# A change to a kernel

A Trainium2 kernel in raw Bass. Each change is traced through the code before it is run; then its result is given, and at the end why.

## The inputs

From the reference program:

~~~python
D_MODEL = 1024
BATCH = 1
SEQ = 1024
DEPTH = 1
DEC_BATCH = 8
DEC_SEQ = 8
PAST_LEN = 1024
PAGE_SIZE = 128
HEAD_DIM = 64
SSD_HEADS = 8
SSD_WIDTH = SSD_HEADS * HEAD_DIM
SSD_GROUPS = 2
SSD_HPG = SSD_HEADS // SSD_GROUPS
D_STATE = 128
CONV_WIDTH = 4
CONV_CH = SSD_WIDTH + 2 * SSD_GROUPS * D_STATE
SSD_CHUNK = 256
DT_MIN = 0.001
DT_MAX = 0.1
ATT_HEADS = 8
ATT_WIDTH = ATT_HEADS * HEAD_DIM
KV_HEADS = 2
GQA_GROUP = ATT_HEADS // KV_HEADS
KV_WIDTH = KV_HEADS * HEAD_DIM
CMP_BLOCK = 32
SEL_BLOCK = 64
TOP_N = 16
N_LOCAL_BLOCKS = 2
WINDOW = 512
QUERY_BLOCK = 128
N_BRANCH = 3
ROT_DIM = HEAD_DIM // 4
ROPE_THETA = 500000.0
MIX_WIDTH = SSD_WIDTH + ATT_WIDTH
COL_SIZES = (SSD_WIDTH, CONV_CH, SSD_HEADS, ATT_WIDTH, 2 * KV_WIDTH, 2 * KV_WIDTH, 2 * KV_WIDTH, N_BRANCH * ATT_HEADS, ATT_WIDTH)
IN_COLS = SSD_WIDTH + CONV_CH + SSD_HEADS + ATT_WIDTH + 6 * KV_WIDTH + N_BRANCH * ATT_HEADS + ATT_WIDTH
EPS = 1e-6
kernel_name = 'hybrid_ssd_nsa_adaln_step'
~~~

The reference program's inputs, by name, type and shape:

~~~text
x_prompt: float32 [1, 1024, 1024]
x_sample: float32 [8, 8, 1024]
cache_cmp_kv: float32 [1, 80, 128, 2, 2, 64]
cache_slc_kv: float32 [1, 80, 128, 2, 2, 64]
state_win_kv: float32 [1, 8, 512, 2, 2, 64]
state_conv: float32 [1, 8, 3, 1024]
state_ssm: float32 [1, 8, 8, 64, 128]
page_table: int32 [8, 8]
c_prompt: float32 [1, 1024]
c_sample: float32 [8, 1024]
w_ada: float32 [1, 1024, 3072]
b_ada: float32 [1, 3072]
norm_g: float32 [1, 1024]
w_in: float32 [1, 1024, 3360]
conv_w: float32 [1, 4, 1024]
conv_b: float32 [1, 1024]
dt_bias: float32 [1, 8]
a_log: float32 [1, 8]
d_skip: float32 [1, 8]
ssd_norm_g: float32 [1, 512]
att_norm_g: float32 [1, 512]
w_out: float32 [1, 1024, 1024]
final_g: float32 [1024]
~~~

## The kernel

This version passes the check below. Parts that the changes do not touch are left out, as marked.

~~~python
import numpy as np
import concourse.bass as bass
from concourse import mybir
from contextlib import ExitStack
F32 = mybir.dt.float32
F32R = mybir.dt.float32r
BF16 = mybir.dt.bfloat16
I32 = mybir.dt.int32
U32 = mybir.dt.uint32
ALU = mybir.AluOpType
ACT = mybir.ActivationFunctionType
AX = mybir.AxisListType
DM = 1024
SEQ = 1024
NB, NT = 8, 8
SR = NB * NT
PAST, PAGE = 1024, 128
NPG = PAST // PAGE
NPOOL = 80
RUN = 8
HD = 64
SH, SG = 8, 2
SW = SH * HD
DS = 128
CW = 4
CCH = SW + 2 * SG * DS
AH, KVH = 8, 2
GQ = AH // KVH
KVW = KVH * HD
CB, SB = 32, 64
WIN = 512
ROT = HD // 4
HR = ROT // 2
THETA = 500000.0
NBR = 3
EPS = 1e-6
NEG = -1.0e30
P = 128
KT8 = DM // P
TT = SEQ // P
NCB = SEQ // CB
TOK = SEQ + SR
C_ZS = 0
C_X = C_ZS + SW
C_DT = C_X + CCH
C_Q = C_DT + SH
C_KC = C_Q + AH * HD
C_KS = C_KC + 2 * KVW
C_KW = C_KS + 2 * KVW
C_G = C_KW + 2 * KVW
C_ZA = C_G + NBR * AH
# ... lines 52 to 106 left out
def build_layer(nc, A, O, where, ncols, gate_dram, out_dram):
    ctx = ExitStack()
    with ctx:
        base = {}
        def sb(name, cols, dt=F32):
            base[name] = nc.sbuf_base
            return ctx.enter_context(nc.sbuf_tensor(name, [P, cols], dt))
        def sem(name):
            return ctx.enter_context(nc.semaphore(name))
        consts = sb("consts", ncols)
        hT = sb("hT", KT8 * TOK)
        W = sb("W", 2 * KT8 * 512)
        U = sb("U", 8 * TOK)
        Y = sb("Y", 9 * 512)
        Q = sb("Q", 9 * 512)
# ... lines 122 to 126 left out
        T = sb("T", 6144)
# ... lines 128 to 133 left out
        Vbd = sb("Vbd", KVH * GQ * HD)
# ... lines 135 to 138 left out
        PS = ctx.enter_context(nc.psum_tensor("PS", [P, 8 * 512], F32))
        def const(name):
            a, n = where[name]
            return consts[:, a:a + n]
# ... lines 143 to 147 left out
        def sm(n):
            a = take[0]
            take[0] += n
            assert take[0] <= 1760
            return small[:, a:a + n]
# ... lines 153 to 184 left out
        def bank(n, a=0, b=512):
            return PS[:, n * 512 + a:n * 512 + b]
        def rows(i):
            return P if i < TT else SR
# ... lines 189 to 194 left out
        s_blocksum = sem('blocksum')
        s_cT = sem('cT')
        s_cTp = sem('cTp')
        s_c_in = sem('c_in')
        s_chunk_done = sem('chunk_done')
        s_chunk_ready = sem('chunk_ready')
        s_cbm = sem('cbm')
        s_cm_zeroed = sem('cm_zeroed')
        s_cmasked = sem('cmasked')
        s_cmp_in = sem('cmp_in')
        s_cmp_values = sem('cmp_values')
        s_consts_in = sem('consts_in')
        s_conv = sem('conv')
        s_conv_silu = sem('conv_silu')
        s_conv_stored = sem('conv_stored')
        s_copied = sem('copied')
        s_csil = sem('csil')
        s_cs_ready = sem('cs_ready')
        s_cs_sums = sem('cs_sums')
# ... lines 214 to 225 left out
        s_empty_dve = sem('empty_dve')
        s_eps = sem('eps')
        s_exp = sem('exp')
        s_fill = sem('fill')
        s_final = sem('final')
        s_froot = sem('froot')
# ... lines 232 to 302 left out
        s_values = sem('values')
# ... lines 304 to 321 left out
        s_z_out = sem('z_out')
# ... lines 323 to 329 left out
        GROUPS = [[(0, 256, w_ada[:, n * 256:(n + 1) * 256]), (256, 512, w_ada[:, DM + n * 256:DM + (n + 1) * 256])] for n in range(4)]
# ... lines 331 to 340 left out
        SLOT = (0, 1, 0, 1, None, 1, 0, 1, 0, 0, 0, 1, 0)
# ... lines 342 to 345 left out
        def arrived(eng, g):
            eng.wait_ge(wload[SLOT[g]], 16 * sum(len(GROUPS[n]) for n in range(g + 1) if SLOT[n] == SLOT[g]))
        stores = {}
        def store(eng, dst, src, signal=s_stored, **kw):
            stores[signal.name] = (signal, stores.get(signal.name, (signal, 0))[1] + 16)
            eng.dma_start(dst, src, **kw).then_inc(signal, 16)
# ... lines 352 to 368 left out
        UCOLS, SAMPLE_CUT = (512, 288, 512), (256, 128, 256)
        raw = [T[:, 3328 + 1115 * n:3328 + 1115 * (n + 1)] for n in range(2)]
        raw_s = [r[:, SEQ + 3:].rearrange("p (b t) -> p b t", t=NT + 3) for r in raw]
        XA, XB = 363, 726
        X_PARTS = [((2 * n, 0, XA), (2 * n + 1, XA, XB - XA), (4 + n, XB, TOK - XB)) for n in range(2)]
# ... lines 374 to 395 left out
        NAT = (0, 1, 2, 3, 4, 6, 5, 7)
        STATE_BANK = (7, 4, 1, 2, 3, 0, 5, 6)
# ... lines 398 to 404 left out
        PP = T[:, 1024:2816]
        PPs, PPw, PPc = PP[:, 0:1088], PP[:, 1088:1664], PP[:, 1664:1792]
        PTs = T[:, 2816:4864].rearrange("p (n r) -> p n r", r=P)
        QS = OTb[:, :].rearrange("p (b h t) -> p b h t", b=NB, h=AH)
# ... lines 409 to 411 left out
        Pb = [T[:, n * 1024:(n + 1) * 1024] for n in range(4)]
        QD = [T[:, 5120 - 1024 * n:6144 - 1024 * n].rearrange("p (h t) -> p h t", h=AH) for n in range(2)]
        KT = {"s": KTs, "w": KTw}
        KXW_AT = [[0, 320], [256, 512]]
        KXW = [hT3[:, j, 0:512] for j in range(2)]
        def keys_on(half, k, i, kv, lo, n):
            rows = HALF[half]
            if kv == half:
                return KT[k][rows, lo:lo + n]
            if k == "s":
                return KTx[rows, lo:lo + n]
            j = i // 6
            return KXW[j][rows, lo - KXW_AT[j][half]:lo - KXW_AT[j][half] + n]
        PT = [hT3[:, n, 0:512] for n in range(2, KT8)] + [W[:, 2048 + n * 512:2560 + n * 512] for n in range(4)]
        NPT = len(PT)
        OT = OTb[:, :]
# ... lines 428 to 431 left out
        Z_AHEAD, Z_AMID = [[9, 10], [12], [14], [16]], [11, 13, 15, 17]
        def z_tile(u):
            return u if u <= TT else (u - 1) % 9
        def z_bank(u):
            return 4 if u < 9 else 6 if u == 10 else 7
# ... lines 437 to 440 left out
        HALF = [slice(HD * n, HD * n + HD) for n in range(2)]
        HEADS = {1: [g + GQ * k for g in range(GQ) for k in range(KVH)], 4: [0, 1, 4, 5, 2, 3, 6, 7], 8: list(range(AH))}
        HEADS[2] = HEADS[1]
        UNITS, BUNDLES = [], []
# ... lines 445 to 452 left out
        def keys(u):
            i, k, _, nh = UNITS[u]
            if k == "c":
                return 0, 2, 2 * P
            a = 0 if k == "s" else max(0, i - WIN // P)
            return a, i + 1 - a, 1024 // nh
        def score_parts(u):
            i, k, h, nh = UNITS[u]
            a, n, step = keys(u)
            if nh > 1:
                return [[(HEADS[nh][h + m], a * P, n * P, m * step) for m in range(x * nh // 2, (x + 1) * nh // 2)] for x in range(2)]
            cut = n * P // 2
            return [[(HEADS[nh][h], a * P, cut, 512 - cut)], [(HEADS[nh][h], a * P + cut, cut, 512)]]
        def has_edge(u):
            return UNITS[u][1] == "w" and UNITS[u][0] >= WIN // P
        def scores(u):
            i, k, h, nh = UNITS[u]
            a, n, step = keys(u)
            at = u % 2 * 1024 + (0 if nh > 1 else 512 - n * P // 2)
            return PS[:, at:at + nh * step].rearrange("p (h s) -> p h s", h=nh)[:, :, 0:n * P] if nh > 1 else PS[:, at:at + n * P].unsqueeze(1)
        def blocks(bundle):
            us = BUNDLES[bundle]
            _, k, h0, nh = UNITS[us[0]]
            _, n, step = keys(us[0])
            if k == "c":
                return [(None, 0, 0, [(us[0], 0), (us[0], P)])]
            slots = range(h0, h0 + nh * len(us))
            out = []
            for t in range(n):
                for kv in range(KVH):
                    mine = [s for s in slots if HEADS[nh][s] // GQ == kv]
                    out.append((kv, t, HEADS[nh][mine[0]], [(us[(s - h0) // nh], (s - h0) % nh * step + t * P) for s in mine]))
            return out
        TGROUPS, OF_BUNDLE = [], []
        for m in range(len(BUNDLES)):
            bl, first = blocks(m), len(TGROUPS)
            per = 4 // len(bl[0][3])
            TGROUPS += [(m, bl[x:x + per]) for x in range(0, len(bl), per)]
            OF_BUNDLE.append(range(first, len(TGROUPS)))
        def ends_branch(g):
            m = TGROUPS[g][0]
            u = BUNDLES[m][-1]
            return g == OF_BUNDLE[m][-1] and UNITS[u][2] + UNITS[u][3] == AH
        CGROUPS = [g for g, (m, _) in enumerate(TGROUPS) if UNITS[BUNDLES[m][0]][1] == "c"]
        def last_turn(u):
            return FILLS["T", OF_BUNDLE[next(m for m, us in enumerate(BUNDLES) if u in us)][-1]][0] + 1
        MIX = [TT] + list(range(TT))
        OUTPUT = ("GATE", "SCALE", "TURN", "OUT", "RES", "SQUARE", "ROOT", "FINAL")
        NAMES = {"q": "QT", "z": "SAMPLE", "s": "S", "d": "MASK", "x": "SOFTMAX", "t": "T", "p": "EMPTY", "v": "V", "k": "BACK", "c": "COPY", "m": "SUM",
                 "g": "GATE", "a": "SCALE", "u": "TURN", "o": "OUT", "r": "RES", "n": "SQUARE", "h": "ROOT", "f": "FINAL"}
        ORDER = (
            "qqssddxdsxttspvxpxtmqspvttspvdxtptcpsxzptdspxkdvdvdtptscxptpdvtxssdgmdtppxakvvvvustdtcpvvxpvxvtpkscodtptxsptpdtv"
            "tppxsmqtdovopovxgokssdttdpvvvxxpovvvtatscpdpstxkovvptdptstptdopvxvpvvvxvcrussdtrtpnotxdppoxqossdtdptxpottvptxrps"
            "sdtptdmxpotoptsgvvxavpdvpvvvvxktspsduotxtdopptxscsdtpdtvvvxvvvxpvrvsspdttppodtpxxkotpqssdtcpottxvdpptoxtpmkssndp"
            "ttpdvxvxvfvpvssdttdpvxvvvvvvxgsprsttdxdoapxoptpctsspudottpxdvvvspxdtptpxotpkssttddpvvvvpvvvvxvxsstptrcpdndotxxkv"
# ... lines 508 to 511 left out
            "pttpvvvvpvvcorkoogooaruoofoonrohooofrnhf")
        STEPS, seen = [], {}
        for letter in ORDER:
            m = seen[letter] = seen.get(letter, -1) + 1
            STEPS.append((NAMES[letter], {"o": m // 8, "r": m // 2, "h": TT - 1 + m}.get(letter, m)))
        AGAIN, times = [], {}
        for step in STEPS:
            AGAIN.append(times.get(step, 0))
            times[step] = AGAIN[-1] + 1
        FILLS, OWNER, EMPTIED = {}, [], []
        for what, u in STEPS:
            for _ in range({"QT": 1, "T": 1, "BACK": 1, "TURN": 2}.get(what, 0)):
                FILLS.setdefault((what, u), []).append(len(OWNER))
                OWNER.append("dve" if what in ("BACK", "QT") or (what != "TURN" and len(OWNER) % 2) or (what == "TURN" and len(FILLS[what, u]) > 1)
                             else "act")
                EMPTIED.append(OWNER.count(OWNER[-1]))
        def emptying(what, u):
            return FILLS["T", u] if what == "EMPTY" else FILLS.get((what, u), []) if what != "T" else []
        def turn_parts(what, u, n):
            b = bank(4 + emptying(what, u)[n] % 2)
            if what == "TURN":
                return [(mixT(MIX[u], n), b[:, 0:4 * rows(MIX[u])])]
            cols = P * sum(len(bl[3]) for bl in TGROUPS[u][1])
            return [(PT[u % NPT][:, 0:cols], b[:, 0:cols])]
        def q_bank(u):
            return bank(4 + FILLS["QT", u][0] % 2) if u else bank(6)
        xre = [hT3[:, 2 * n:2 * n + 2, 512:1024] for n in range(2)]
        res = [hT3[:, 4 + 2 * n:6 + 2 * n, 512:1024] for n in range(2)]
        gate_p, fin_g = W[:, 0:DM], W[:, DM:2 * DM]
        gate_s = [hst[0:SR, :], cmpm[0:SR, :]]
        def mixT(u, n):
            return (Y3, Q3)[n][:, u, 0:4 * rows(u)]
        ssq, fss, eps2 = st[:, 260:278], st[:, 280:289], st[:, 289:290]
        wo = U[:, 0:8192].rearrange("p (k c) -> p k c", k=8)
        smp = U[0:SR, 0:1536].rearrange("p (h n d) -> p h n d", h=AH, n=NBR)
        def heads(ap, r=P):
            return ap[0:r].rearrange("p (h d) -> p h d", d=HD)
        def over_d(ap, r=P):
            return ap[0:r].unsqueeze(2).broadcast_to([r, SH, HD])
        chains = {"dve": 0, "act": 0, "pool": 0}
        def after(eng, key, chain, ins):
            chains[key] += 1
            ins.then_inc(chain, 1)
            eng.wait_ge(chain, chains[key])
        block = ctx.enter_context(nc.Block())
        @block.gpsimd
        def _(pool):
# ... lines 559 to 612 left out
            for i in range(TT + 1):
# ... lines 614 to 644 left out
                nc.gpsimd.tensor_tensor(heads(xw[n], r), heads(xdt[n], r), over_d(to_end[i], r), ALU.mult).then_inc(s_xw, 1)
            pool.wait_ge(s_z_out, 9)
            pool.wait_ge(s_sums_exp, 3)
            pool.wait_ge(s_nat_in, 16 * NB)
# ... lines 649 to 651 left out
            def load_window(p):
                for b in range(2):
                    pool.dma_start(pgw[:, b], A["state_win_kv"][0][2 * p + b].rearrange("(j t) a h d -> t j (a h d)", t=P)).then_inc(s_window, 16)
            def load_runs(p):
                for b in range(2):
                    c = 2 + 2 * p + b
                    pool.indirect_dma_start(pgs[:, b].rearrange("p t c -> p (t c)"), None, cache_runs,
                                            bass.IndirectOffsetOnAxis(ap=idx[:, c:c + 1].bitcast(U32), axis=0)).then_inc(s_pages[b], 16)
# ... lines 660 to 682 left out
        def _(act):
            def alink(ins):
                after(act, "act", s_act_chain, ins)
            act.wait_ge(s_c_in, 32)
            act.activation(Y[0:9, 1024:2048], Y[0:9, 0:1024], ACT.Silu).then_inc(s_csil, 1)
            def mean_square(i):
                act.wait_ge(xin[i], 16)
                x = U[:, i * DM:(i + 1) * DM] if i < TT else xs_in
                if i:
                    act.wait_ge(s_squares, i)
                act.activation(Y[0:rows(i), 3328:4352], x, ACT.Square, accum_out=ss[0:rows(i), i:i + 1]).then_inc(s_squares, 1)
            def hidden(ct, half, b):
                act.activation(hT3[:, ct, half * 512:half * 512 + 512], bank(b), ACT.Identity,
                               scale=s1T[:, ct, 0:1], bias=shT[:, ct, 0:1]).then_inc(s_hT_act, 1)
# ... lines 697 to 748 left out
            def z_silu(u):
                s, i = u // 9, z_tile(u)
                r = rows(i)
                act.wait_ge(s_z_out, u + 1)
                if u == 0:
                    act.wait_ge(s_tailT, 1)
# ... lines 755 to 769 left out
            def z_square(u):
                r = rows(u)
                act.wait_ge(s_zmul, u + 1)
                act.activation(zt[u % 2][0:r], Y3[0:r, u, :], ACT.Square, accum_out=ssq[0:r, 2 * u:2 * u + 1]).then_inc(s_ysq, 1)
# ... lines 774 to 799 left out
            for i in range(TT - 1):
# ... lines 801 to 804 left out
                z_silu(i + 2)
            for n, b in enumerate(NAT[0:6]):
                act.wait_ge(s_natT, n + 1)
                if n == 0:
                    act.wait_ge(s_chunk_done, TT)
                act.activation(hTs[:, b, :], bank(b), ACT.Copy).then_inc(s_hTs_act, 1)
            act.wait_ge(s_z_out, 9)
            for b in range(4, NB):
                for c in range(4):
                    act.activation(nat[:, b, c, :], nat_in[:, b, c, :], ACT.Identity, scale=edec[:, c, b:b + 1]).then_inc(s_decayed_act, 1)
            for u in (7, 8):
                z_square(u)
            act.wait_ge(s_state_new, 8)
            act.wait_ge(s_conv_stored, 48)
            def queries_act(u):
                act.wait_ge(s_fill, FILLS["QT", u][0] + 1)
                for kv in range(KVH):
                    ins = act.activation(QD[u % 2][HALF[kv], GQ * kv:GQ * kv + GQ, :],
                                         q_bank(u)[HALF[kv]].rearrange("p (h t) -> p h t", h=GQ), ACT.Copy, scale=HD ** -0.5)
                ins.then_inc(s_qlead, 1)
            for p in range(NB // 2):
                for u in Z_AHEAD[p]:
                    z_silu(u)
                for n in (0, 2, 4):
                    act.wait_ge(s_turned, 10 * p + n + 1)
# ... lines 830 to 833 left out
                for n, X in ((0, PPc), (2, PPw), (1, PPs)):
                    act.wait_ge(s_smp_max, 3 * p + (0, 2, 1).index(n) + 1)
                    act.activation(X, X, ACT.Exp, bias=snmax[:, n:n + 1], accum_out=ssum[:, n:n + 1]).then_inc(s_smp_exp, 1)
                    if p == NB // 2 - 1 and n == 2:
                        queries_act(0)
                act.wait_ge(s_turned, 10 * p + 7)
# ... lines 840 to 846 left out
            for (what, u), again in zip(STEPS, AGAIN):
# ... lines 848 to 854 left out
                if what == "GATE":
# ... lines 856 to 862 left out
                    act.activation(q, q, ACT.Sqrt, scale=1.0 / SW, bias=eps2[0:r]).then_inc(s_root, 1)
                if what == "ROOT" or (what == "GATE" and u > 1):
                    v = u if what == "ROOT" else u - 2
                    act.wait_ge(s_squared, v + 1)
# ... lines 867 to 872 left out
                if what == "SOFTMAX":
                    i, k, h, nh = UNITS[u]
                    a, n, step = keys(u)
                    S = scores(u) if k != "c" else None
                    act.wait_ge(s_max, u + 1)
                    if k == "c":
                        act.activation(Pb[u % 4][:, 0:step], Pb[u % 4][:, 0:step], ACT.Exp).then_inc(s_exp, 1)
                    else:
                        if u >= 4:
                            act.wait_ge(s_fill, last_turn(u - 4))
                        for m in range(nh):
                            ins = act.activation(Pb[u % 4][:, m * step:m * step + n * P], S[:, m, :], ACT.Exp,
                                                 bias=sneg_m[u % 2][:, m:m + 1],
                                                 accum_out=dsum[i % 2][:, " sw".index(k), HEADS[nh][h + m]:HEADS[nh][h + m] + 1])
                        ins.then_inc(s_exp, 1)
                if what == "COPY":
                    i, k = u // 2, "sw"[u % 2]
                    act.wait_ge(s_values, [g for g in range(len(TGROUPS)) if ends_branch(g) and g not in CGROUPS][u] + 1)
                    if u:
                        act.wait_ge(s_fill, FILLS["BACK", u - 1][0] + 1)
                    act.activation(OT, bank(6), ACT.Copy).then_inc(s_copied, 1)
                for n, F in enumerate(emptying(what, u)):
                    if what == "QT":
                        if u:
                            queries_act(u)
                    if OWNER[F] == "act":
                        act.wait_ge(s_fill, F + 1)
                        if what == "EMPTY" and u >= NPT:
                            act.wait_ge(s_values, u - NPT + 1)
                        if what == "EMPTY" and NPT - 4 <= u < NPT:
                            act.wait_ge(s_z_out, 18)
                        for d, s in turn_parts(what, u, n):
                            ins = act.activation(d, s, ACT.Copy)
                        ins.then_inc(s_empty_act, 1)
        @block.vector
        def _(dve):
            def link(ins):
                after(dve, "dve", s_dve_chain, ins)
# ... lines 911 to 916 left out
            def normalize(i):
                x = U[:, i * DM:(i + 1) * DM] if i < TT else xs_in
                nc.vector.tensor_scalar(x, x, rms[0:rows(i), i:i + 1], None, ALU.mult).then_inc(s_xn, 1)
            def hidden(ct, half, b):
                nc.vector.tensor_scalar(hT3[:, ct, half * 512:half * 512 + 512], bank(b),
                                        s1T[:, ct, 0:1], shT[:, ct, 0:1], ALU.mult, ALU.add).then_inc(s_hT_dve, 1)
# ... lines 923 to 926 left out
            for p in range(4):
# ... lines 928 to 931 left out
                dve.wait_ge(s_mod_summed, p + 1)
                c = slice(2 * p, 2 * p + 2)
                sums = bank(7, 160 + 36 * p, 196 + 36 * p).rearrange("p (s c r) -> p s c r", s=2, r=9)
                nc.vector.tensor_tensor(shT[:, c, :], sums[:, 0], shiftb[:, c].unsqueeze(2).broadcast_to([P, 2, 9]), ALU.add).then_inc(s_modT, 1)
# ... lines 936 to 988 left out
            def rope_all(X, heads):
                for i0 in range(0, TT, 4):
                    link(rope(X, i0, i0 + 4, P, heads))
                rope(X, TT, TT + 1, SR, heads).then_inc(s_rope, 1)
                roped[0] += 1
                dve.wait_ge(s_rope, roped[0])
# ... lines 995 to 1038 left out
            for ct in range(8):
# ... lines 1040 to 1066 left out
                if ct == 4:
# ... lines 1068 to 1070 left out
                    for k in range(KVH):
                        q = slice(64 * k, 64 * k + 64)
                        nc.vector.tensor_scalar(QS[q, :, GQ * k:GQ * k + GQ, :], bank(6, 0, 256)[q].rearrange("p (g b t) -> p b g t", g=GQ, t=NT),
                                                HD ** -0.5, None, ALU.mult).then_inc(s_smp_q, 1)
            link(nc.vector.memset(hst[:, :], 0.0))
            dve.wait_ge(s_tailT, 1)
# ... lines 1077 to 1099 left out
            def z_mul(u):
                y = Y3[0:rows(u), u, :]
                dve.wait_ge(s_silu, u + 1)
                nc.vector.tensor_tensor(y, y, zt[u % 2][0:rows(u)], ALU.mult).then_inc(s_zmul, 1)
            ssd_masks(0)
            for i in range(TT + 1):
# ... lines 1106 to 1124 left out
                if i == TT:
                    for g in range(SG):
                        nc.vector.tensor_tensor(heads(yo[:, 256 * g:256 * g + 256], r), bank(6, 0, 256)[SR * g:SR * g + SR].rearrange("p (h d) -> p h d", d=HD),
                                                from_start[i][0:r, 4 * g:4 * g + 4].unsqueeze(2).broadcast_to([r, 4, HD]), ALU.mult).then_inc(s_yoff, 1)
                nc.vector.tensor_tensor(y, heads(bank(5), r), heads(sk[i % 2], r), ALU.add).then_inc(s_ydiag, 1)
                dve.wait_ge(s_ydiag, i + 1)
# ... lines 1131 to 1152 left out
            def row_max(n, X):
                link(nc.vector.reduce_max(smax[:, n:n + 1], X, AX.X))
                nc.vector.tensor_scalar(snmax[:, n:n + 1], smax[:, n:n + 1], -1.0, None, ALU.mult).then_inc(s_smp_max, 1)
            def queries_dve(u):
                dve.wait_ge(s_qlead, u + 1)
                for kv in range(KVH):
                    ins = nc.vector.tensor_scalar(QD[u % 2][HALF[1 - kv], GQ * kv:GQ * kv + GQ, :],
                                                  q_bank(u)[HALF[kv]].rearrange("p (h t) -> p h t", h=GQ), HD ** -0.5, None, ALU.mult)
                ins.then_inc(s_empty_dve, 1)
            for p in range(NB // 2):
# ... lines 1163 to 1216 left out
                if p == 1:
                    dve.wait_ge(s_z_out, 14)
                    for j in range(2):
                        for half in range(2):
# ... lines 1221 to 1223 left out
            for (what, u), again in zip(STEPS, AGAIN):
# ... lines 1225 to 1252 left out
                if what == "SCALE":
# ... lines 1254 to 1257 left out
                    link(nc.vector.reciprocal(q, q))
                    for s, M in enumerate((Y3, Q3)):
                        nc.vector.tensor_scalar(M[0:r, tile, :], M[0:r, tile, :], q[:, s:s + 1], None, ALU.mult).then_inc(s_scaled, 1)
                    if u == 2:
# ... lines 1262 to 1268 left out
                if what == "SOFTMAX":
                    i, k, h, nh = UNITS[u]
                    a, n, step = keys(u)
                    dve.wait_ge(s_scores, u + 1)
                    if k == "c":
                        C = Pb[u % 4][:, 0:step].rearrange("p (h c) -> p h c", h=AH)
                        S = PS[:, u % 2 * 1024:u % 2 * 1024 + 1024].rearrange("p (k s) -> p k s", k=KVH)[:, :, 0:P]
                        if u >= 4:
                            dve.wait_ge(s_fill, last_turn(u - 4))
                        link(nc.vector.tensor_scalar(cbias, cm[:, i, :], -1.0, -NEG, ALU.add, ALU.mult))
                        link(nc.vector.tensor_tensor(C.rearrange("p (k g) c -> p k g c", k=KVH), S.rearrange("p k (g c) -> p k g c", g=GQ),
                                                     cbias.unsqueeze(1).unsqueeze(1).broadcast_to([P, KVH, GQ, NCB]), ALU.add))
                        link(nc.vector.tensor_reduce(cmax, C, AX.X, ALU.max))
                        nc.vector.tensor_tensor(C, C, cmax.unsqueeze(2).broadcast_to([P, AH, NCB]), ALU.subtract).then_inc(s_max, 1)
                    else:
                        if u >= 2:
                            dve.wait_ge(s_exp, u - 1)
                        nc.vector.tensor_reduce(sneg_m[u % 2][:, 0:nh], scores(u), AX.X, ALU.max, negate=True).then_inc(s_max, 1)
                if what == "T" and u in CGROUPS:
                    c = BUNDLES[TGROUPS[u][0]][0]
                    i = UNITS[c][0]
                    C = Pb[c % 4][:, 0:256].rearrange("p (h c) -> p h c", h=AH)
                    dve.wait_ge(s_exp, c + 1)
                    link(nc.vector.tensor_tensor(C, C, cm[:, i, :].unsqueeze(1).broadcast_to([P, AH, NCB]), ALU.mult))
                    nc.vector.tensor_reduce(dsum[i % 2][:, 0, :], C, AX.X, ALU.add).then_inc(s_cmasked, 1)
                for n, F in enumerate(emptying(what, u)):
                    if what == "QT":
                        if u:
                            queries_dve(u)
                    elif OWNER[F] == "dve" and what != "BACK":
                        dve.wait_ge(s_fill, F + 1)
                        if what == "EMPTY" and u >= NPT:
                            dve.wait_ge(s_values, u - NPT + 1)
                        if what == "EMPTY" and NPT - 4 <= u < NPT:
                            dve.wait_ge(s_z_out, 18)
                        for d, s in turn_parts(what, u, n):
                            ins = nc.vector.tensor_copy(d, s)
                        ins.then_inc(s_empty_dve, 1)
                if what in ("SUM", "BACK"):
                    i, n = (u, 0) if what == "SUM" else (u // 2, 1 + u % 2)
                    d = dsum[i % 2][:, n, :]
                    link(nc.vector.tensor_scalar(wgt, d, 1e-30, None, ALU.max))
                    link(nc.vector.reciprocal(wgt, wgt))
                    link(nc.vector.tensor_tensor(wgt, wgt, gtmp[:, i, n * AH:(n + 1) * AH], ALU.mult))
                    o = Q3[:, i, :]
                    if what == "SUM":
                        dve.wait_ge(s_values, CGROUPS[i] + 1)
                        nc.vector.tensor_tensor(heads(o), heads(bank(6)), over_d(wgt), ALU.mult).then_inc(s_csum, 1)
                        dve.wait_ge(s_csum, i + 1)
                    else:
                        F = FILLS[what, u][0]
                        dve.wait_ge(s_fill, F + 1)
                        back = bank(4 + F % 2).rearrange("p (g k d) -> p k g d", g=GQ, k=KVH)
                        w = wgt.rearrange("p (k g) -> p k g", k=KVH).unsqueeze(3).broadcast_to([P, KVH, GQ, HD])
                        nc.vector.tensor_tensor(spare.rearrange("p (k g d) -> p k g d", k=KVH, g=GQ), back, w, ALU.mult).then_inc(s_empty_dve, 1)
                        dve.wait_ge(s_empty_dve, EMPTIED[F])
                        link(nc.vector.tensor_tensor(o, o, spare, ALU.add))
        @block.tensor
        def _(pe):
            pe.wait_ge(s_csil, 1)
            pe.wait_ge(s_ident_in, 16)
# ... lines 1330 to 1334 left out
            def mod_group(g, at, b):
                arrived(pe, at)
                for k in range(KT8):
                    ins = nc.tensor.matmul(bank(b)[32 * (k % 4):32 * (k % 4) + 32], cT[:, k, :], Wk[SLOT[at]][:, k, :],
                                           start=(k < 4), stop=(k >= 4))
                ins.then_inc(s_mod, 1)
            def mod(p):
                if p:
                    pe.wait_ge(s_mod_copied, p)
                mod_group(p, p, 6)
            def mod_sum(p):
                pe.wait_ge(s_mod_copied, p + 1)
                if p:
                    pe.wait_ge(s_modT, 2 * p)
                for c in range(4):
                    a = 160 + 36 * p + 9 * c
                    ins = nc.tensor.matmul(bank(7, a, a + 9), modc[p % 2][:, c * P:(c + 1) * P], sel, start=True, stop=True)
                ins.then_inc(s_mod_summed, 1)
            def turn_x(ct, half, b):
                for j in range(4):
                    i = 4 * half + j
                    ins = nc.tensor.transpose(bank(b, j * P, j * P + P), U[:, i * DM + ct * P:i * DM + ct * P + P], ident)
                ins.then_inc(s_xT, 1)
            def turn_first(p):
                pe.wait_ge(s_xn, 4)
                pe.wait_ge(s_hT_act, p)
                turn_x(2 * p, 0, 4)
                pe.wait_ge(s_hT_dve, p)
                turn_x(2 * p + 1, 0, 5)
            def turn_second(n):
                pe.wait_ge(s_xn, TT)
                if n < 3:
                    pe.wait_ge(s_hT_act, 4)
                    pe.wait_ge(s_hT_dve, 4)
                else:
                    pe.wait_ge((s_hT_act, s_hT_dve)[(n - 3) % 2], 4 + (n - 3) // 2 + 1)
                turn_x(n, 1, 4 + n % 3)
# ... lines 1372 to 1442 left out
            for h in range(GQ):
                nc.tensor.matmul(bank(7, 0, P)[32 * h:32 * h + 32], const("fold"), block_parts[:, P:], start=True, stop=True)
            nc.tensor.matmul(bank(7, P, P + NCB), block_parts[:, 0:P], const("fold"), start=True, stop=True).then_inc(s_cmp_values, 1)
            def z_unit(u):
                s, i = u // 9, z_tile(u)
                if u % 9 == 0:
                    arrived(pe, (G_ZS, G_ZA)[s])
                if u == 9:
                    pe.wait_ge(s_state_added, STATE_BANK.index(7) + 1)
                if u == 10:
                    pe.wait_ge(s_state_added, STATE_BANK.index(6) + 1)
                if u:
                    pe.wait_ge(s_silu, u if u != 10 else 9)
                for k in range(KT8):
# ... lines 1457 to 1460 left out
                    for n in range(2):
                        ins = nc.tensor.matmul(bank(z_bank(u), 0, 256)[SR * n:SR * n + SR], hT3[:, k, SEQ:], w[:, n * 256:(n + 1) * 256],
                                               start=(k == 0), stop=(k == KT8 - 1))
                ins.then_inc(s_z_out, 1)
            pe.wait_ge(s_kv_evac_act, 14)
            for ct in range(8):
# ... lines 1467 to 1480 left out
                if ct in (1, 2):
# ... lines 1482 to 1485 left out
                    pe.wait_ge(s_gate_rows, ct - 1) if ct > 1 else None
                    nc.tensor.matmul(bank(7)[0:9], sel, modc[1 + ct], start=True, stop=True).then_inc(s_mod_summed, 1)
                if ct in (0, 1):
                    mod_group(4 + ct, G_GATE + ct, 6)
                if ct == 4:
                    pe.wait_ge(s_dtrep, 5)
                    pe.wait_ge(s_gate_rows, 2)
                    nc.tensor.matmul(bank(7, 0, P), dtcols, const("tri"), start=True, stop=True).then_inc(s_cs_sums, 1)
                if ct == 3:
                    pe.wait_ge(s_rope, 4)
# ... lines 1496 to 1540 left out
            def ssd_B(i):
# ... lines 1542 to 1561 left out
                D = dec[n] if i < TT else decs
# ... lines 1563 to 1603 left out
            for m in range(8):
# ... lines 1605 to 1611 left out
                q = slice(32 * h, 32 * h + 32)
                nc.tensor.matmul(bank(STATE_BANK[m]), xw[0][q, c * P:(c + 1) * P], Bblk[c // 2][q], start=True, stop=True).then_inc(s_state_new, 1)
            def turn(G, parts):
                if G == 0:
                    pe.wait_ge(s_state_added, STATE_BANK.index(4) + 1)
                if G == 1:
                    pe.wait_ge(s_state_added, STATE_BANK.index(5) + 1)
                if G >= 2:
                    pe.wait_ge((s_turned_act, s_turned_dve)[G % 2], (G - 2) // 2 + 1)
                for a, src in parts:
                    n = src.shape[1]
                    ins = nc.tensor.transpose(bank(4 + G % 2, a, a + P)[0:n], src, ident)
                ins.then_inc(s_turned, 1)
            def queries_turned(u):
                for g in range(GQ):
                    ins = nc.tensor.transpose(q_bank(u)[:, g * P:(g + 1) * P], Q3[:, u, g * P:(g + 1) * P], ident)
                ins.then_inc(s_fill, 1)
            for p in range(NB // 2):
                for u in Z_AHEAD[p]:
# ... lines 1631 to 1662 left out
                pe.wait_ge(s_pc_norm, p + 1)
                nc.tensor.matmul(bank(3, 256, 384), const("gsum"), PPc, start=True, stop=True).then_inc(s_group_sum, 1)
                if p == NB // 2 - 1:
                    pe.wait_ge(s_orow, p)
# ... lines 1667 to 1683 left out
                if p == NB // 2 - 1:
                    pe.wait_ge(s_empty_dve, 1)
                halves = [slice(64 * b, 64 * b + 64) for b in range(2)]
                def weighted_sum(o, t0, vals, nt, tn, Vn):
                    for t in range(nt):
                        for b, q in enumerate(halves):
                            nc.tensor.matmul(o[q], PTs[:, t0 + t, q], vals[:, b, t, P:], start=(t == 0), stop=False)
                    for q in halves:
                        ins = nc.tensor.matmul(o[q], PTs[0:SR, tn, q], Vn[0:SR, TT, :], start=False, stop=True)
                    return ins
                nc.tensor.matmul(bank(6, 0, P), PTs[:, 12, :], cmpm3[:, p // 2, P:], start=True, stop=True)
                weighted_sum(bank(6, 2 * P, 3 * P), 8, pgw, WIN // P, 14, Vw3).then_inc(s_window_sum, 1)
                pe.wait_ge(s_turned_act, 5 * p + 5)
                pe.wait_ge(s_turned_dve, 5 * p + 5)
                weighted_sum(bank(6, P, 2 * P), 0, pgs, NPG, 13, Vs3).then_inc(s_smp_sum, 1)
            def emptied(F):
                if F >= 0:
                    pe.wait_ge({"act": s_empty_act, "dve": s_empty_dve}[OWNER[F]], EMPTIED[F])
            for (what, u), again in zip(STEPS, AGAIN):
                if what in ("GATE", "SCALE", "RES", "SQUARE", "ROOT", "FINAL", "SUM", "COPY", "SOFTMAX", "EMPTY", "SAMPLE"):
                    continue
                tile = MIX[u] if what in OUTPUT else None
                r = rows(tile) if what in OUTPUT else None
                if what == "TURN":
                    pe.wait_ge(s_scaled, 2 * u + 2)
                    for n, F in enumerate(FILLS[what, u]):
                        emptied(F - 2)
                        for c in range(4):
                            ins = nc.tensor.transpose(bank(4 + F % 2, c * r, (c + 1) * r), (Y3, Q3)[n][0:r, tile, c * P:(c + 1) * P],
                                                      ident[0:r, 0:r])
                        ins.then_inc(s_fill, 1)
                    continue
                if what == "OUT" and u == 0:
                    if again == 0:
                        pe.wait_ge(s_wo_scaled, KT8)
                        for F in FILLS["TURN", u]:
                            emptied(F)
                    k = again
                    for half in range(2):
                        ins = nc.tensor.matmul(bank(7)[SR * half:SR * half + SR], mixT(tile, k // 4)[:, k % 4 * r:(k % 4 + 1) * r],
                                               wo[:, k, half * 512:(half + 1) * 512], start=(k == 0), stop=(k == KT8 - 1))
                    if k == KT8 - 1:
                        ins.then_inc(s_out, 2)
                    continue
                if what == "OUT":
                    half, n = again // 4, again % 4
                    if again == 0:
                        for F in FILLS["TURN", u]:
                            emptied(F)
                    if n == 0:
                        pe.wait_ge(s_gated, 2 * u + half)
# ... lines 1735 to 1744 left out
                elif what == "S":
# ... lines 1746 to 1754 left out
                    if k == "c":
                        for g in range(GQ):
                            for kv, q in enumerate(HALF):
                                at = base + kv * 512 + g * NCB
                                ins = nc.tensor.matmul(PS[:, at:at + NCB], QD[i % 2][q, kv * GQ + g, :], KcT[q, 0:NCB], start=True, stop=True)
                        ins.then_inc(s_scores, 1)
                        continue
                    if nh > 2:
                        for x in range(2):
                            o = PS[:, base + x * 512:base + x * 512 + nh // 2 * step].rearrange("p (h s) -> p h s", s=step)
                            nc.tensor.matmul(o, identb, masks[:, 4 * P - step:].unsqueeze(1).broadcast_to([P, nh // 2, step]), start=True, stop=False)
                    for x, pair in enumerate(zip(*score_parts(u))):
                        for half, (hh, lo, m, c) in enumerate(pair):
                            if nh > 2:
                                stop = x == nh // 2 - 1
                            else:
                                stop = nh == 1 and half == 0 and not has_edge(u)
                            ins = nc.tensor.matmul(PS[:, base + c:base + c + m], QD[i % 2][HALF[half], hh, :], keys_on(half, k, i, hh // GQ, lo, m),
                                                   start=nh <= 2, stop=stop)
                    if nh > 2:
                        ins.then_inc(s_scores, 1)
                elif what == "MASK":
                    i, k, h, nh = UNITS[u]
                    if k == "c" or nh > 2:
                        continue
                    first, second = (u % 2 * 1024 + parts[0][3] for parts in score_parts(u))
                    m = score_parts(u)[0][0][2]
                    if has_edge(u):
                        nc.tensor.matmul(PS[:, first:first + P], identb, edgeb, start=False, stop=True)
                    if nh == 2:
                        nc.tensor.matmul(PS[:, first + m - P:first + m], identb, causb, start=False, stop=True)
                    nc.tensor.matmul(PS[:, second + m - P:second + m], identb, causb, start=False, stop=True).then_inc(s_scores, 1)
                elif what == "T":
                    F = FILLS[what, u][0]
                    m, bl = TGROUPS[u]
                    pe.wait_ge(s_exp, BUNDLES[m][-1] + 1)
                    if u in CGROUPS:
                        pe.wait_ge(s_cmasked, CGROUPS.index(u) + 1)
                    emptied(F - 2)
                    for n, (unit, c) in enumerate(x for b in bl for x in b[3]):
                        ins = nc.tensor.transpose(bank(4 + F % 2, n * P, (n + 1) * P), Pb[unit % 4][:, c:c + P], ident)
                    ins.then_inc(s_fill, 1)
                elif what == "V":
                    m, bl = TGROUPS[u]
                    i, k = UNITS[BUNDLES[m][0]][0:2]
                    a, n, _ = keys(BUNDLES[m][0])
                    emptied(FILLS["T", u][0])
                    if k == "c":
                        pe.wait_ge(s_orow, 4)
                    if k == "c" and i:
                        pe.wait_ge(s_copied, 2 * i)
                    if k == "s" and u - 1 in CGROUPS:
                        pe.wait_ge(s_csum, i + 1)
                    if k == "w" and ends_branch(u - 1):
                        pe.wait_ge(s_copied, 2 * i + 1)
                    if k == "c":
                        for kk in range(KVH):
                            ins = nc.tensor.matmul(bank(6, kk * 256, (kk + 1) * 256), PT[u % NPT][:, kk * P:(kk + 1) * P],
                                                   Vbd[:, kk * 256:(kk + 1) * 256], start=True, stop=True)
                    else:
                        V3, at = Vs3 if k == "s" else Vw3, 0
                        for kv, t, h0, where_h in bl:
                            w, c = len(where_h) * P, h0 % GQ * P
                            ins = nc.tensor.matmul(bank(6, c, c + w)[64 * kv:64 * kv + 64], V3[:, a + t, kv * HD:(kv + 1) * HD],
                                                   PT[u % NPT][:, at:at + w], start=(t == 0), stop=(t == n - 1))
                            at += w
                    ins.then_inc(s_values, 1)
                elif what == "BACK":
                    F = FILLS[what, u][0]
                    pe.wait_ge(s_copied, u + 1)
                    emptied(F - 2)
                    for g in range(GQ):
                        ins = nc.tensor.transpose(bank(4 + F % 2, g * P, (g + 1) * P), OT[:, g * P:(g + 1) * P], ident)
                    ins.then_inc(s_fill, 1)
        @block.sync
        def _(sp):
# ... lines 1831 to 1838 left out
            def load_x(i):
                sp.dma_start(U[:, i * DM:(i + 1) * DM], A["x_prompt"][0][i * P:(i + 1) * P, :]).then_inc(xin[i], 16)
# ... lines 1841 to 1843 left out
            USED = {g: (s_mod, g + 1) for g in range(4)} | {G_GATE: (s_mod, 5), G_GATE + 1: (s_mod, 6)}
# ... lines 1845 to 1902 left out
            for signal, count in stores.values():
                sp.wait_ge(signal, count)
_IN = ['x_prompt', 'x_sample', 'cache_cmp_kv', 'cache_slc_kv', 'state_win_kv', 'state_conv', 'state_ssm',
       'page_table', 'c_prompt', 'c_sample', 'w_ada', 'b_ada', 'norm_g', 'w_in', 'conv_w', 'conv_b',
       'dt_bias', 'a_log', 'd_skip', 'ssd_norm_g', 'att_norm_g', 'w_out', 'final_g']
_OUT = [("y_prompt", (1, SEQ, DM)), ("y_sample", (NB, NT, DM)),
# ... lines 1909 to 1914 left out
def kernel(**inputs):
# ... lines 1916 to 1921 left out
    A = {n[3:]: nc.dram_tensor(n, a.shape, mybir.dt.from_np(a.dtype), kind="ExternalInput").ap()
         for n, a in arrays.items()}
    O = {n: nc.dram_tensor("out_" + n, shape, F32, kind="ExternalOutput").ap() for n, shape in _OUT}
    gate_dram = nc.dram_tensor("gate_rows", (9, DM), F32).ap()
    out_dram = nc.dram_tensor("sample_heads", (NB, AH * NT, NBR * HD), F32).ap()
# ... lines 1927 to 1930 left out
~~~

## The check

Each version is built for the chip and then run in the instruction-level simulator with its race detector on. The run must end, and the outputs must be finite and agree with the reference within bounds. A version can fail by a data race, a semaphore race, a deadlock, NaN or inf, wrong values, a read of memory that it has not written, or a refusal by the build. The simulator fills memory that was never written with NaN and refuses most reads of bytes that still belong to an earlier tile.

## Change 1, to the kernel above

~~~diff
--- before.py
+++ after.py
@@ -201,6 +201,7 @@
         s_cbm = sem('cbm')
         s_cm_zeroed = sem('cm_zeroed')
         s_cmasked = sem('cmasked')
+        s_cturned = sem('cturned')
         s_cmp_in = sem('cmp_in')
         s_cmp_values = sem('cmp_values')
         s_consts_in = sem('consts_in')
@@ -495,7 +496,7 @@
             return g == OF_BUNDLE[m][-1] and UNITS[u][2] + UNITS[u][3] == AH
         CGROUPS = [g for g, (m, _) in enumerate(TGROUPS) if UNITS[BUNDLES[m][0]][1] == "c"]
         def last_turn(u):
-            return FILLS["T", OF_BUNDLE[next(m for m, us in enumerate(BUNDLES) if u in us)][-1]][0] + 1
+            return FILLED[FILLS["T", OF_BUNDLE[next(m for m, us in enumerate(BUNDLES) if u in us)][-1]][0]]
         MIX = [TT] + list(range(TT))
         OUTPUT = ("GATE", "SCALE", "TURN", "OUT", "RES", "SQUARE", "ROOT", "FINAL")
         NAMES = {"q": "QT", "z": "SAMPLE", "s": "S", "d": "MASK", "x": "SOFTMAX", "t": "T", "p": "EMPTY", "v": "V", "k": "BACK", "c": "COPY", "m": "SUM",
@@ -518,15 +519,18 @@
         for step in STEPS:
             AGAIN.append(times.get(step, 0))
             times[step] = AGAIN[-1] + 1
-        FILLS, OWNER, EMPTIED = {}, [], []
+        FILLS, OWNER, EMPTIED, FILLED = {}, [], [], []
         for what, u in STEPS:
             for _ in range({"QT": 1, "T": 1, "BACK": 1, "TURN": 2}.get(what, 0)):
                 FILLS.setdefault((what, u), []).append(len(OWNER))
-                OWNER.append("dve" if what in ("BACK", "QT") or (what != "TURN" and len(OWNER) % 2) or (what == "TURN" and len(FILLS[what, u]) > 1)
+                OWNER.append(None if what == "T" and u in CGROUPS else "dve" if what in ("BACK", "QT") or (what != "TURN" and len(OWNER) % 2) or (what == "TURN" and len(FILLS[what, u]) > 1)
                              else "act")
                 EMPTIED.append(OWNER.count(OWNER[-1]))
+                FILLED.append(len(OWNER) - OWNER.count(None))
         def emptying(what, u):
-            return FILLS["T", u] if what == "EMPTY" else FILLS.get((what, u), []) if what != "T" else []
+            if what in ("T", "EMPTY"):
+                return FILLS["T", u] if what == "EMPTY" and u not in CGROUPS else []
+            return FILLS.get((what, u), [])
         def turn_parts(what, u, n):
             b = bank(4 + emptying(what, u)[n] % 2)
             if what == "TURN":
@@ -817,7 +821,7 @@
             act.wait_ge(s_state_new, 8)
             act.wait_ge(s_conv_stored, 48)
             def queries_act(u):
-                act.wait_ge(s_fill, FILLS["QT", u][0] + 1)
+                act.wait_ge(s_fill, FILLED[FILLS["QT", u][0]])
                 for kv in range(KVH):
                     ins = act.activation(QD[u % 2][HALF[kv], GQ * kv:GQ * kv + GQ, :],
                                          q_bank(u)[HALF[kv]].rearrange("p (h t) -> p h t", h=GQ), ACT.Copy, scale=HD ** -0.5)
@@ -879,7 +883,10 @@
                         act.activation(Pb[u % 4][:, 0:step], Pb[u % 4][:, 0:step], ACT.Exp).then_inc(s_exp, 1)
                     else:
                         if u >= 4:
-                            act.wait_ge(s_fill, last_turn(u - 4))
+                            if UNITS[u - 4][1] == "c":
+                                act.wait_ge(s_cmasked, UNITS[u - 4][0] + 1)
+                            else:
+                                act.wait_ge(s_fill, last_turn(u - 4))
                         for m in range(nh):
                             ins = act.activation(Pb[u % 4][:, m * step:m * step + n * P], S[:, m, :], ACT.Exp,
                                                  bias=sneg_m[u % 2][:, m:m + 1],
@@ -889,14 +896,14 @@
                     i, k = u // 2, "sw"[u % 2]
                     act.wait_ge(s_values, [g for g in range(len(TGROUPS)) if ends_branch(g) and g not in CGROUPS][u] + 1)
                     if u:
-                        act.wait_ge(s_fill, FILLS["BACK", u - 1][0] + 1)
+                        act.wait_ge(s_fill, FILLED[FILLS["BACK", u - 1][0]])
                     act.activation(OT, bank(6), ACT.Copy).then_inc(s_copied, 1)
                 for n, F in enumerate(emptying(what, u)):
                     if what == "QT":
                         if u:
                             queries_act(u)
                     if OWNER[F] == "act":
-                        act.wait_ge(s_fill, F + 1)
+                        act.wait_ge(s_fill, FILLED[F])
                         if what == "EMPTY" and u >= NPT:
                             act.wait_ge(s_values, u - NPT + 1)
                         if what == "EMPTY" and NPT - 4 <= u < NPT:
@@ -1289,14 +1296,19 @@
                     i = UNITS[c][0]
                     C = Pb[c % 4][:, 0:256].rearrange("p (h c) -> p h c", h=AH)
                     dve.wait_ge(s_exp, c + 1)
+                    if u >= NPT:
+                        dve.wait_ge(s_values, u - NPT + 1)
+                    if NPT - 4 <= u < NPT:
+                        dve.wait_ge(s_z_out, 18)
                     link(nc.vector.tensor_tensor(C, C, cm[:, i, :].unsqueeze(1).broadcast_to([P, AH, NCB]), ALU.mult))
+                    nc.vector.transpose(PT[u % NPT][:, 0:256], Pb[c % 4][:, 0:256]).then_inc(s_cturned, 1)
                     nc.vector.tensor_reduce(dsum[i % 2][:, 0, :], C, AX.X, ALU.add).then_inc(s_cmasked, 1)
                 for n, F in enumerate(emptying(what, u)):
                     if what == "QT":
                         if u:
                             queries_dve(u)
                     elif OWNER[F] == "dve" and what != "BACK":
-                        dve.wait_ge(s_fill, F + 1)
+                        dve.wait_ge(s_fill, FILLED[F])
                         if what == "EMPTY" and u >= NPT:
                             dve.wait_ge(s_values, u - NPT + 1)
                         if what == "EMPTY" and NPT - 4 <= u < NPT:
@@ -1307,6 +1319,8 @@
                 if what in ("SUM", "BACK"):
                     i, n = (u, 0) if what == "SUM" else (u // 2, 1 + u % 2)
                     d = dsum[i % 2][:, n, :]
+                    if what == "SUM":
+                        dve.wait_ge(s_cmasked, i + 1)
                     link(nc.vector.tensor_scalar(wgt, d, 1e-30, None, ALU.max))
                     link(nc.vector.reciprocal(wgt, wgt))
                     link(nc.vector.tensor_tensor(wgt, wgt, gtmp[:, i, n * AH:(n + 1) * AH], ALU.mult))
@@ -1317,7 +1331,7 @@
                         dve.wait_ge(s_csum, i + 1)
                     else:
                         F = FILLS[what, u][0]
-                        dve.wait_ge(s_fill, F + 1)
+                        dve.wait_ge(s_fill, FILLED[F])
                         back = bank(4 + F % 2).rearrange("p (g k d) -> p k g d", g=GQ, k=KVH)
                         w = wgt.rearrange("p (k g) -> p k g", k=KVH).unsqueeze(3).broadcast_to([P, KVH, GQ, HD])
                         nc.vector.tensor_tensor(spare.rearrange("p (k g d) -> p k g d", k=KVH, g=GQ), back, w, ALU.mult).then_inc(s_empty_dve, 1)
@@ -1697,6 +1711,8 @@
                 pe.wait_ge(s_turned_dve, 5 * p + 5)
                 weighted_sum(bank(6, P, 2 * P), 0, pgs, NPG, 13, Vs3).then_inc(s_smp_sum, 1)
             def emptied(F):
+                while F >= 0 and OWNER[F] is None:
+                    F -= 2
                 if F >= 0:
                     pe.wait_ge({"act": s_empty_act, "dve": s_empty_dve}[OWNER[F]], EMPTIED[F])
             for (what, u), again in zip(STEPS, AGAIN):
@@ -1785,11 +1801,11 @@
                         nc.tensor.matmul(PS[:, first + m - P:first + m], identb, causb, start=False, stop=True)
                     nc.tensor.matmul(PS[:, second + m - P:second + m], identb, causb, start=False, stop=True).then_inc(s_scores, 1)
                 elif what == "T":
+                    if u in CGROUPS:
+                        continue
                     F = FILLS[what, u][0]
                     m, bl = TGROUPS[u]
                     pe.wait_ge(s_exp, BUNDLES[m][-1] + 1)
-                    if u in CGROUPS:
-                        pe.wait_ge(s_cmasked, CGROUPS.index(u) + 1)
                     emptied(F - 2)
                     for n, (unit, c) in enumerate(x for b in bl for x in b[3]):
                         ins = nc.tensor.transpose(bank(4 + F % 2, n * P, (n + 1) * P), Pb[unit % 4][:, c:c + P], ident)
@@ -1798,9 +1814,11 @@
                     m, bl = TGROUPS[u]
                     i, k = UNITS[BUNDLES[m][0]][0:2]
                     a, n, _ = keys(BUNDLES[m][0])
-                    emptied(FILLS["T", u][0])
                     if k == "c":
+                        pe.wait_ge(s_cturned, i + 1)
                         pe.wait_ge(s_orow, 4)
+                    else:
+                        emptied(FILLS["T", u][0])
                     if k == "c" and i:
                         pe.wait_ge(s_copied, 2 * i)
                     if k == "s" and u - 1 in CGROUPS:
@@ -1808,9 +1826,11 @@
                     if k == "w" and ends_branch(u - 1):
                         pe.wait_ge(s_copied, 2 * i + 1)
                     if k == "c":
-                        for kk in range(KVH):
-                            ins = nc.tensor.matmul(bank(6, kk * 256, (kk + 1) * 256), PT[u % NPT][:, kk * P:(kk + 1) * P],
-                                                   Vbd[:, kk * 256:(kk + 1) * 256], start=True, stop=True)
+                        for h in range(AH):
+                            for j in range(4):
+                                q, a = slice(32 * j, 32 * j + 32), h // GQ * 256 + j * HD
+                                ins = nc.tensor.matmul(bank(6, h * HD, (h + 1) * HD)[q], PT[u % NPT][q, 32 * h:32 * h + 32],
+                                                       Vbd[q, a:a + HD], start=True, stop=True)
                     else:
                         V3, at = Vs3 if k == "s" else Vw3, 0
                         for kv, t, h0, where_h in bl:
~~~

### Trace

1. Hunks in order.
- `s_cturned` is a new semaphore.
- `last_turn` returns `FILLED[...]`.
- `OWNER` is None for compressed-branch (c) T fills, `FILLED` counts the real fills, and `emptying` gives [] for them.
- ACT: four waits on `s_fill`/`s_cmasked` (queries, SOFTMAX on Pb reuse, COPY, emptying).
- DVE: at a c `T`, waits on `s_values`/`s_z_out` and a `transpose` into `PT[u % NPT][:, 0:256]`; the fill waits are recounted; SUM waits `s_cmasked`.
- PE: `emptied` skips None, c `T` is skipped, c `V` waits `s_cturned` and issues 32 small matmuls into bank 6.

2. Does the DVE transpose give what PE reads? It handles 32x32 blocks independently, as the Trainium skill states in its VectorE page. With NCB = 1024/32 = 32, C is 8 heads by 32 columns. Block (j, h) becomes `PT[32j+c, 32h+t] = C[32j+t, 32h+c]`. The stationary operand `PT[q, 32h:32h+32]` therefore has c on partitions and query t on columns. Output rows `[q]` are queries 32j..32j+31. That is the right set.

3. Is the moving operand right? The old product took rows (g, c) of PT for kk and columns kk*256 + g*64, so Vbd holds V of kk at rows 32g, columns kk*256+g*64. The new `a = h // GQ * 256 + j * HD` with rows 32j picks that diagonal block. First trip h=0, j=0: rows 0:32, columns 0:64, output columns 0:64. Middle h=5, j=2: rows 64:96, columns 384:448, which is block g=2 of kk=1, output 320:384. Last h=7, j=3: rows 96:128, columns 448:512, output 448:512. The old output column of head h=kk*4+g was kk*256+g*64 = 64h. All agree.

4. PSUM legality of the 32 matmuls: each is start and stop on its own, so clearing bits over bank x quadrant loses nothing. Four row tiles write one bank; do they collide? Row tile j writes only quadrant j. The skill's PSUM page measures the collision for different row tiles into one bank x quadrant, and says different quadrants are independent. No two row tiles share a quadrant here. The vendor sentence on row tiles per bank is broader, so this stays a small residue. Operands start at 0/32/64/96, and K=32 slices of `xw[0][q]` are already used.

5. Transpose operands: Pb is a view of T, default F32; PT is a view of hT or W, default F32. Both dims, 128 and 256, divide by 32. One SBUF input and an SBUF output. The multiply into C goes through `link`, which waits the chain before the transpose starts, so the same-engine read after write is ordered.

6. Pb reuse. ACT at unit c+4 waits `s_cmasked` on the reduce that follows the transpose. Is the transpose's read covered? VectorE is a strict FIFO queue, and the reduce's completion comes after the transpose. The kernel signals only the last of several DVE instructions elsewhere too (`queries_dve`). DVE's own c unit with u >= 4 uses `last_turn(u-4)`. Could u-4 be a c unit? The UNITS lines are left out. If it were, the write after read would be on the same queue, behind the wait that `link` puts on the `cbias` instruction before C is written.

7. Fill counts. Say F=0 QT, F=1 QT, F=2 the c turn, F=3 T1. OWNER = dve, dve, None, dve. FILLED = 1, 2, 2, 3. PE increments `s_fill` for F=0, 1, 3, reaching 3 at F=3, and the waiter uses 3. EMPTIED at F=3 is 3 (dve), after queries 0 and 1. The next F=4 (T2) is act: FILLED 4, EMPTIED 1; PE calls `emptied(2)`, OWNER[2] None, goes to F=0, dve 1. That is the last real fill with an even number. For F=5, `emptied(3)` waits dve 3. Every printed `s_fill` wait uses FILLED. COPY and BACK use fills that are never None.

8. PT slot reuse. c turn u writes slot u%10; the previous reader is V(u-10). DVE waits `s_values >= u-9`, and V(u-10) gives exactly that, one increment per V in order. Slots 6..9 lie in W and keep the `s_z_out` 18 wait. For u=0 the slot is in hT columns 0:512: the old `s_fill` wait is gone there. What orders the z units that read it? DVE waited `s_z_out` 14 at p==1 (tiles 0..3 done), and it also waited `s_scores` for the c unit, which PE issues after z unit 17. Closed.

9. Deadlock: the `s_values` wait now sits at T, earlier than at EMPTY. Does V(u-10) precede T(u) in ORDER? The group numbers follow from counting t, v, m and c letters. A first count with six groups per branch in tile 2 puts tile 3's c at 27, but then no `m` follows V27 before V28.

10. Correcting that: COPY 4 sits after V22, and eight groups per branch put tile 2's s at 15..22, w at 23..30, tile 3's c at 31. The `m` after V31 confirms it. The c groups are 0, 5, 14, 31, 48, 73 in the printed letters. T14 comes after V9 (needs V4). T31 comes after V30 (needs V21). T48 comes after V39 (needs V38). T73 comes after V72 (needs V63). The wait is satisfied by earlier PE steps each time. Four ORDER lines are left out, so the later c groups are not counted.

11. V for c: PE waits `s_cturned >= i+1`. DVE transposes once per tile in tile order, so i+1 is right. PE keeps `s_orow` 4 and `s_copied` 2i, so bank 6 is free of ACT's read of the previous tile. V of s waits `s_csum`, so SUM has read bank 6 before it is overwritten. The last matmul carries `s_values`; matmuls complete in program order, so later writers of the slot are held.

12. Removed waits: PE no longer waits `s_cmasked`, but it no longer reads C either. DVE used to know the reduce was done through `s_fill` of the c turn; SUM now waits `s_cmasked >= i+1` before reading `dsum`. T step i precedes SUM i on DVE (V0 before m0, V5 before m1), so no self-wait. `a`, `q` and `h` are rebound in V only; other branches unpack their own.

13. Weighing: the printed lines show no fault. The riskiest new access is PE's read of `PT[u % NPT][q, ...]` written by DVE, closed by `pe.wait_ge(s_cturned, i + 1)`; the slot reuse is closed by `dve.wait_ge(s_values, u - NPT + 1)`. Residues are the uncounted ORDER lines and the row tiles sharing bank 6. The forecast is that it passes.

Verdict before the run: it passes the check (chance of passing: 83 in 100).

### Result

The version passed the check. It also gave the right result on a Trainium2 chip.

## Why change 1 passed

A near version failed with a data race:

~~~text
PsumBankConflict: PSUM bank conflict (core 0): PE WRITE(PS) and the earlier DVE READ(PS) both use PSUM bank 5, partitions 0-31, and nothing orders them: the earlier instruction is DVE instruction #540 and engine PE is only synchronized with DVE instructions through #539.
Prior Instruction I-2393 : DVE TensorCopy wait:S[fill]>=4 out=[dt.float32@hT_set+4352:[[8704, 128], [1, 512]]] in=[dt.float32@PS_set+2560:[[4096, 128], [1, 512]]]  update:S[empty_dve]++1
[cut]
~~~

From that version to this one (the hunks that bear on the fault; 6 others are left out):

~~~diff
--- before.py
+++ after.py
@@ -520,13 +520,16 @@
             AGAIN.append(times.get(step, 0))
             times[step] = AGAIN[-1] + 1
-        FILLS, OWNER, EMPTIED = {}, [], []
+        FILLS, OWNER, EMPTIED, FILLED = {}, [], [], []
         for what, u in STEPS:
-            for _ in range({"QT": 1, "T": u not in CGROUPS, "BACK": 1, "TURN": 2}.get(what, 0)):
+            for _ in range({"QT": 1, "T": 1, "BACK": 1, "TURN": 2}.get(what, 0)):
                 FILLS.setdefault((what, u), []).append(len(OWNER))
-                OWNER.append("dve" if what in ("BACK", "QT") or (what != "TURN" and len(OWNER) % 2) or (what == "TURN" and len(FILLS[what, u]) > 1)
+                OWNER.append(None if what == "T" and u in CGROUPS else "dve" if what in ("BACK", "QT") or (what != "TURN" and len(OWNER) % 2) or (what == "TURN" and len(FILLS[what, u]) > 1)
                              else "act")
                 EMPTIED.append(OWNER.count(OWNER[-1]))
+                FILLED.append(len(OWNER) - OWNER.count(None))
         def emptying(what, u):
-            return FILLS.get(("T", u), []) if what == "EMPTY" else FILLS.get((what, u), []) if what != "T" else []
+            if what in ("T", "EMPTY"):
+                return FILLS["T", u] if what == "EMPTY" and u not in CGROUPS else []
+            return FILLS.get((what, u), [])
         def turn_parts(what, u, n):
             b = bank(4 + emptying(what, u)[n] % 2)
@@ -1709,4 +1712,6 @@
                 weighted_sum(bank(6, P, 2 * P), 0, pgs, NPG, 13, Vs3).then_inc(s_smp_sum, 1)
             def emptied(F):
+                while F >= 0 and OWNER[F] is None:
+                    F -= 2
                 if F >= 0:
                     pe.wait_ge({"act": s_empty_act, "dve": s_empty_dve}[OWNER[F]], EMPTIED[F])
~~~

The easiest place to break is the shared `s_empty_dve` count. `EMPTIED` numbers a fill in the order of fills, while DVE increments in the order of its own steps, and the two orders must agree.

The near version gave the compressed turns no number (`"T": u not in CGROUPS`), so every later number moved, and wherever an odd number of compressed turns came before, the bank and a T fill's owner moved too. There QT0, QT1, T1, T2 and QT2 are fills 0 to 4. T2 is fill 3: bank 5, owner dve, `EMPTIED` 3. `ORDER` has T2, then `q` (QT2), then `p` (EMPTY 2), so `queries_dve(2)` makes the third increment before the copy. PE's next bank 5 fill, likely T3, waits for 3 and is released early. The message's TensorCopy waits `S[fill]>=4`, reads bank 5 and writes `hT_set+4352`, which is 4 × 1088, `PT[2]`. #539 is likely the last QT2 instruction.

The passing version keeps the number with `None if what == "T" and u in CGROUPS`. T1 is fill 3 (dve, 3), T2 fill 4 (act), QT2 fill 5 (dve, 4). DVE empties T1 before QT2, so the orders agree. `FILLED` corrects the fill count and `F -= 2` finds the last real user of the bank.

The code supplies the counting rule, the message the missing order. The skill page's bank × quadrant rule makes it a collision.

The trace in hindsight. The forecast was right, but step 7, which decided it, closed too early. Its numbers recount correctly (`FILLED` 1, 2, 2, 3; fill 4 is act; `emptied(3)` waits dve 3). It never compared the order of DVE's increments with `EMPTIED`, the risk the near version shows.

Step 9 is false in "six groups per branch in tile 2": it is eight, as step 10 corrects. Step 10's c groups 0, 5, 14, 31, 48, 73 and their V bounds recount correctly.

Step 8's "after z unit 17" rested on left-out lines, and the uncounted `ORDER` lines remained open. The pass settles both for this program. The correct chip result supports step 4 on row tiles in separate quadrants of bank 6.

To carry over. When a change removes some users of alternating banks that share a completion counter, list the counter's increments in the issuing engine's own step order and compare them with the numbers the waiter uses, since renumbering can move both bank and owner.
